# PSUM tiles for the start-up matmul and elementwise chains of the hybrid short-conv / GDN layer kernel

A Trainium2 kernel in Tile, reviewed for correctness before it was run.

## The reference

~~~python
import jax, jax.numpy as jnp
from jax import lax
import numpy as np
D_MODEL = 2048
BATCH = 1
SEQ = 256
DEPTH = 1
DEC_BATCH = 8
DEC_SEQ = 4
PAST_LEN = 2048
PAGE_SIZE = 128
D_CONV = D_MODEL // 2
CONV_A_WIDTH = 3
N_HEADS = 8
HEAD_DIM = 128
D_GDN = N_HEADS * HEAD_DIM
GDN_CONV_WIDTH = 4
CHUNK = 64
D_FF = 4 * D_MODEL
ALPHA = (2 * DEPTH) ** 0.25
BETA_INIT = (8 * DEPTH) ** -0.25
LN_EPS = 1e-5
NORM_EPS = 1e-6
SPLITS = (D_CONV, D_CONV, D_CONV, D_GDN, D_GDN, D_GDN, D_GDN, N_HEADS, N_HEADS, D_MODEL, D_MODEL)
D_PROJ = sum(SPLITS)
kernel_name = 'hybrid_shortconv_gdn_deepnorm_step'
def layer_norm(x, g, b):
    xf = x.astype(jnp.float32)
    mu = jnp.mean(xf, -1, keepdims=True)
    var = jnp.mean(jnp.square(xf - mu), -1, keepdims=True)
    return ((xf - mu) * lax.rsqrt(var + LN_EPS) * g.astype(jnp.float32) + b.astype(jnp.float32)).astype(x.dtype)
def l2norm(x):
    xf = x.astype(jnp.float32)
    return xf * lax.rsqrt(jnp.sum(xf * xf, -1, keepdims=True) + NORM_EPS)
def causal_depthwise_conv(u, buf, w):
    K = w.shape[0]
    L = u.shape[1]
    full = jnp.concatenate([buf.astype(u.dtype), u], axis=1)
    out = sum(full[:, j:j + L] * w[j] for j in range(K))
    return out, full[:, -(K - 1):]
def gated_delta_rule(q, k, v, g, beta, S0):
    Bsz, L, H, DK = q.shape
    DV = v.shape[-1]
    C = min(CHUNK, L)
    Lp = -(-L // C) * C
    pad = Lp - L
    if pad:
        padf = lambda a: jnp.pad(a, [(0, 0), (0, pad)] + [(0, 0)] * (a.ndim - 2))
        q, k, v, g, beta = padf(q), padf(k), padf(v), padf(g), padf(beta)
    N = Lp // C
    def chunks(a):
        return a.reshape(Bsz, N, C, H, -1).transpose(1, 0, 3, 2, 4)
    qc = chunks(q * (DK ** -0.5))
    kc = chunks(k)
    vc = chunks(v)
    gc = chunks(g[..., None])[..., 0]
    bc = chunks(beta[..., None])
    gcum = jnp.cumsum(gc, axis=-1)
    idx = jnp.arange(C)
    causal = idx[:, None] >= idx[None, :]
    strict = idx[:, None] > idx[None, :]
    diff = gcum[..., :, None] - gcum[..., None, :]
    decay = jnp.where(causal, jnp.exp(jnp.where(causal, diff, 0.0)), 0.0)
    kb = kc * bc
    M = jnp.where(strict, jnp.einsum('nbhid,nbhjd->nbhij', kb, kc) * decay, 0.0)
    eye = jnp.eye(C, dtype=jnp.float32)
    T = lax.linalg.triangular_solve(eye + M, jnp.broadcast_to(eye, M.shape),
                                    left_side=True, lower=True, unit_diagonal=True)
    u = T @ (vc * bc)
    w = T @ (kb * jnp.exp(gcum)[..., None])
    attn = jnp.einsum('nbhid,nbhjd->nbhij', qc, kc) * decay
    glast = gcum[..., -1:]
    kdec = kc * jnp.exp(glast - gcum)[..., None]
    qdec = qc * jnp.exp(gcum)[..., None]
    def step(S, xs):
        qd, kd, u_c, w_c, a_c, gl = xs
        v_new = u_c - w_c @ S
        o = qd @ S + a_c @ v_new
        S = S * jnp.exp(gl)[..., None] + jnp.einsum('bhcd,bhce->bhde', kd, v_new)
        return S, o
    S, o = lax.scan(step, S0, (qdec, kdec, u, w, attn, glast))
    o = o.transpose(1, 0, 3, 2, 4).reshape(Bsz, Lp, H, DV)[:, :L]
    return o, S
def hybrid_layer(x, conv_a_buf, gdn_buf, S0, w_in, conv_a_w, gdn_conv_w, a_log, dt_bias, gdn_norm_w,
                 w_a_out, w_b_out, w_o, ln1_g, ln1_b, w_up, w_down, ln2_g, ln2_b):
    Bsz, L, _ = x.shape
    proj = x @ w_in
    split_points = np.cumsum(SPLITS)[:-1].tolist()
    gB, gC, h, q, k, v, z, b_logit, a_logit, m_a, m_b = jnp.split(proj, split_points, axis=-1)
    conv_out, new_conv_a = causal_depthwise_conv(gC * h, conv_a_buf, conv_a_w)
    y_a = (gB * conv_out) @ w_a_out
    qkv, new_gdn_buf = causal_depthwise_conv(jnp.concatenate([q, k, v], -1), gdn_buf, gdn_conv_w)
    q, k, v = jnp.split(jax.nn.silu(qkv), 3, axis=-1)
    hs = (Bsz, L, N_HEADS, HEAD_DIM)
    qh = l2norm(q.reshape(hs))
    kh = l2norm(k.reshape(hs))
    vh = v.reshape(hs).astype(jnp.float32)
    beta = jax.nn.sigmoid(b_logit.astype(jnp.float32))
    g = -jnp.exp(a_log.astype(jnp.float32)) * jax.nn.softplus(a_logit.astype(jnp.float32) + dt_bias.astype(jnp.float32))
    o, S = gated_delta_rule(qh, kh, vh, g, beta, S0.astype(jnp.float32))
    o = o * lax.rsqrt(jnp.mean(o * o, -1, keepdims=True) + NORM_EPS) * gdn_norm_w.astype(jnp.float32)
    o = o * jax.nn.silu(z.reshape(hs).astype(jnp.float32))
    y_b = o.reshape(Bsz, L, D_GDN).astype(x.dtype) @ w_b_out
    merged = jax.nn.sigmoid(m_a) * y_a + jax.nn.sigmoid(m_b) * y_b
    x = layer_norm(ALPHA * x + merged @ w_o, ln1_g, ln1_b)
    hid = jnp.square(jax.nn.relu(x @ w_up))
    x = layer_norm(ALPHA * x + hid @ w_down, ln2_g, ln2_b)
    return x, new_conv_a, new_gdn_buf, S.astype(S0.dtype)
def run_trunk(x, st_conv_a, st_gdn_conv, st_gdn, w_in, conv_a_w, gdn_conv_w, a_log, dt_bias, gdn_norm_w,
              w_a_out, w_b_out, w_o, ln1_g, ln1_b, w_up, w_down, ln2_g, ln2_b):
    ca, cg, sg = [], [], []
    for l in range(DEPTH):
        x, c1, c2, s = hybrid_layer(x, st_conv_a[l], st_gdn_conv[l], st_gdn[l], w_in[l], conv_a_w[l], gdn_conv_w[l],
                                    a_log[l], dt_bias[l], gdn_norm_w[l], w_a_out[l], w_b_out[l], w_o[l],
                                    ln1_g[l], ln1_b[l], w_up[l], w_down[l], ln2_g[l], ln2_b[l])
        ca.append(c1)
        cg.append(c2)
        sg.append(s)
    return x, jnp.stack(ca), jnp.stack(cg), jnp.stack(sg)
def setup_inputs(seed: int = 0) -> dict:
    key = jax.random.key(seed)
    ks = jax.random.split(key, 24)
    f32 = jnp.float32
    nrm = lambda k, shape, s: jax.random.normal(k, shape, f32) * s
    col_scale = jnp.concatenate([
        jnp.ones((2 * D_CONV,), f32), jnp.full((D_CONV,), BETA_INIT, f32),
        jnp.ones((2 * D_GDN,), f32), jnp.full((D_GDN,), BETA_INIT, f32),
        jnp.ones((D_GDN + 2 * N_HEADS + 2 * D_MODEL,), f32)])
    dt = jnp.exp(jax.random.uniform(ks[5], (DEPTH, N_HEADS), f32, np.log(1e-3), np.log(1e-1)))
    return {
        'x_prompt': nrm(ks[0], (BATCH, SEQ, D_MODEL), 1.0),
        'x_sample': nrm(ks[1], (DEC_BATCH, DEC_SEQ, D_MODEL), 1.0),
        'state_conv_a': nrm(ks[2], (DEPTH, DEC_BATCH, CONV_A_WIDTH - 1, D_CONV), 1.0),
        'state_gdn_conv': nrm(ks[3], (DEPTH, DEC_BATCH, GDN_CONV_WIDTH - 1, 3 * D_GDN), 1.0),
        'state_gdn': nrm(ks[4], (DEPTH, DEC_BATCH, N_HEADS, HEAD_DIM, HEAD_DIM), 0.1),
        'w_in': nrm(ks[6], (DEPTH, D_MODEL, D_PROJ), D_MODEL ** -0.5) * col_scale,
        'conv_a_w': nrm(ks[7], (DEPTH, CONV_A_WIDTH, D_CONV), CONV_A_WIDTH ** -0.5),
        'gdn_conv_w': nrm(ks[8], (DEPTH, GDN_CONV_WIDTH, 3 * D_GDN), GDN_CONV_WIDTH ** -0.5),
        'a_log': jnp.log(jax.random.uniform(ks[9], (DEPTH, N_HEADS), f32, 1.0, 16.0)),
        'dt_bias': dt + jnp.log(-jnp.expm1(-dt)),
        'gdn_norm_w': 1.0 + nrm(ks[10], (DEPTH, HEAD_DIM), 0.02),
        'w_a_out': nrm(ks[11], (DEPTH, D_CONV, D_MODEL), BETA_INIT * D_CONV ** -0.5),
        'w_b_out': nrm(ks[12], (DEPTH, D_GDN, D_MODEL), BETA_INIT * D_GDN ** -0.5),
        'w_o': nrm(ks[13], (DEPTH, D_MODEL, D_MODEL), BETA_INIT * D_MODEL ** -0.5),
        'ln1_g': 1.0 + nrm(ks[14], (DEPTH, D_MODEL), 0.02),
        'ln1_b': nrm(ks[15], (DEPTH, D_MODEL), 0.02),
        'w_up': nrm(ks[16], (DEPTH, D_MODEL, D_FF), BETA_INIT * D_MODEL ** -0.5),
        'w_down': nrm(ks[17], (DEPTH, D_FF, D_MODEL), BETA_INIT * D_FF ** -0.5),
        'ln2_g': 1.0 + nrm(ks[18], (DEPTH, D_MODEL), 0.02),
        'ln2_b': nrm(ks[19], (DEPTH, D_MODEL), 0.02),
    }
def reference(x_prompt, x_sample, state_conv_a, state_gdn_conv, state_gdn, w_in, conv_a_w, gdn_conv_w, a_log,
              dt_bias, gdn_norm_w, w_a_out, w_b_out, w_o, ln1_g, ln1_b, w_up, w_down, ln2_g, ln2_b):
    bp = x_prompt.shape[0]
    dtp = x_prompt.dtype
    z_conv_a = jnp.zeros((DEPTH, bp, CONV_A_WIDTH - 1, D_CONV), dtp)
    z_gdn_conv = jnp.zeros((DEPTH, bp, GDN_CONV_WIDTH - 1, 3 * D_GDN), dtp)
    z_gdn = jnp.zeros((DEPTH, bp, N_HEADS, HEAD_DIM, HEAD_DIM), dtp)
    y_prompt, new_conv_a_prompt, new_gdn_conv_prompt, new_gdn_prompt = run_trunk(
        x_prompt, z_conv_a, z_gdn_conv, z_gdn, w_in, conv_a_w, gdn_conv_w, a_log, dt_bias, gdn_norm_w,
        w_a_out, w_b_out, w_o, ln1_g, ln1_b, w_up, w_down, ln2_g, ln2_b)
    y_sample, new_conv_a_sample, new_gdn_conv_sample, new_gdn_sample = run_trunk(
        x_sample, state_conv_a, state_gdn_conv, state_gdn, w_in, conv_a_w, gdn_conv_w, a_log, dt_bias, gdn_norm_w,
        w_a_out, w_b_out, w_o, ln1_g, ln1_b, w_up, w_down, ln2_g, ln2_b)
    return (y_prompt, y_sample, new_conv_a_prompt, new_gdn_conv_prompt, new_gdn_prompt,
            new_conv_a_sample, new_gdn_conv_sample, new_gdn_sample)
_drawn_inputs = setup_inputs
def setup_inputs(seed=0):
    import zlib
    import numpy as np
    out = dict(_drawn_inputs(seed))
    spreads = {}
    factors = {'gdn_norm_w': 32.5, 'ln1_g': 7.372, 'ln1_b': 7.294, 'ln2_g': 8.091, 'ln2_b': 8.28}
    for name, (base, spread) in spreads.items():
        noise = np.random.default_rng([zlib.crc32(name.encode()), seed]).standard_normal(out[name].shape)
        drawn = base * np.exp(spread * noise) if base else spread * noise
        out[name] = __import__('jax').numpy.asarray(drawn.astype(out[name].dtype))
    for name, factor in factors.items():
        out[name] = (out[name] * factor).astype(out[name].dtype)
    return out
~~~

## The kernel before

This version deadlocked:

~~~text
DeadlockException: Deadlock detected!
Tile raw16_662 (needed by I-663, InstDMACopy from kernel.py::141) is waiting for a slot of tag 'raw' of pool 'wp' (bufs=4); all of that tag's slots are held by raw10_637, raw2_122, raw8_631, raw9_635.
Tile g6_143 (needed by I-245, InstMatmult from kernel.py::793) is waiting for a slot of tag 'g' of pool 'gp' (bufs=4); all of that tag's slots are held by g1_106, g3_140, g4_141, g5_142.
If the tiles on a line above must be live at the same time, raise bufs= for their tag or give some of them another tag.
  line 1628, in kernel: with tile.TileContext(nc) as tc:
~~~

Parts that the change does not touch are left out, as marked.

~~~python
from contextlib import ExitStack
import numpy as np
import concourse.bass as bass
import concourse.tile as tile
from concourse import mybir
from concourse._compat import with_exitstack
F32 = mybir.dt.float32
F32R = mybir.dt.float32r
I32 = mybir.dt.int32
AF = mybir.ActivationFunctionType
ALU = mybir.AluOpType
PSUM = bass.MemoryType.PSUM
P = 128
D = 2048
NP_ = 256
NS = 32
NT = NP_ + NS
NX = NT + 2
KT = D // P
H = 8
DFF = 8192
ALPHA = 2.0 ** 0.25
LN_EPS = 1e-5
NORM_EPS = 1e-6
INV_D = 1.0 / D
C_GB, C_GC, C_H, C_Q, C_K, C_V, C_Z, C_BA, C_MA, C_MB = (
    0, 1024, 2048, 3072, 4096, 5120, 6144, 7168, 7184, 9232)
GW = 256
KB = 4
AHEAD = 3
# ... lines 31 to 85 left out
CF, CF_AT, CI, CI_AT = _constants()
@with_exitstack
def hybrid_kernel(ctx: ExitStack, tc: tile.TileContext, A):
    nc = tc.nc
    ctx.enter_context(tc.manual_schedule())
    def pool(name, bufs=1, **kw):
        return ctx.enter_context(tc.tile_pool(name=name, bufs=bufs, **kw))
# ... lines 93 to 95 left out
    ap_ = pool("ap")
    acp = pool("acp", 2, space=PSUM)
    gp = pool("gp", 4, space=PSUM)
    dp = pool("dp", space=bass.MemoryType.DRAM)
# ... lines 100 to 103 left out
    def gtile():
        n = nm("g")
        return gp.tile([P, 512], F32, tag="g", name=n)
# ... lines 107 to 117 left out
    MUL, ADD, SUB, MIN, MAX = ALU.mult, ALU.add, ALU.subtract, ALU.min, ALU.max
# ... lines 119 to 130 left out
    def load(i, steps=(), between=()):
# ... lines 132 to 134 left out
        t = wp.tile([P, KB, GW], F32, tag="raw", name=nm("raw"))
# ... lines 136 to 145 left out
    def split_hi(i, step=KB):
        if i < len(blocks):
            his[i] = wp.tile([P, KB, GW], F32R, tag="hi", name=nm("hi"))
            for k in range(0, KB, step):
                act.copy(his[i][:, k:k + step], raw[i][:, k:k + step])
    def split_lo(i, step=KB):
        if i < len(blocks):
            los[i] = wp.tile([P, KB, GW], F32R, tag="lo", name=nm("lo"))
# ... lines 154 to 156 left out
    def matmuls(i):
# ... lines 158 to 161 left out
        if first:
            for m in members:
                m["ps"] = acp.tile([P, 2, 512], F32, tag="acc", name=nm("acc"))
# ... lines 165 to 187 left out
    NE, NL = CF_AT["early"], CF_AT["late"]
    cf = cp.tile([P, NE], F32, name="cf")
    ci = cp.tile([P, CI.shape[1]], I32, name="ci")
    ao0 = ap_.tile([P, 2, H, NT], F32, tag="ao", name="ao0").rearrange("p a h t -> p (a h t)")
# ... lines 192 to 203 left out
    xh = xp.tile([P, KT, NT], F32R, tag="XH", name="xh")
    xl = xp.tile([P, KT, NT], F32R, tag="XL", name="xl")
    hw = cp.tile([P, 24, 28], F32, name="hw")
    hwa = cp.tile([P, 8, 19], F32, name="hwa")
    lnp = cp.tile([P, 33], F32, name="lnp")
    wbar = ao0[:, NL - NE:NL - NE + 16 * KT].rearrange("p (k c) -> p k c", c=16)
    arow = cp.tile([P, 2, 8], F32, name="arow")
    epsc = cp.tile([P, 3], F32, name="epsc")
    hmr = cp.tile([P, P], F32R, name="hmr")
    sums_d = dp.tile([4, 2, 256], F32, name="sums_d")
    srow_d = dp.tile([2, 4, 32], F32, name="srow_d")
    four_d = [dp.tile([32, 4, 4], F32, name=f"four_d{G}") for G in range(2)]
    half_d = [[dp.tile([8, 16, 64], F32, name=f"half_d{G}{h}") for h in range(2)] for G in range(2)]
    stBA = cp.tile([P, 32, 32], F32, name="stBA")
# ... lines 218 to 274 left out
    def h_evac(p):
        def f(ps):
            hs = gd["pool"].tile([P, 2, NT], F32, tag="hs", name=nm("hs"))
# ... lines 278 to 323 left out
    def z_evac(p):
        def f(ps):
            sz = gd["pool"].tile([P, 2, NT], F32, tag="hs", name=nm("sz"))
# ... lines 327 to 335 left out
    def sig_evac(ps):
        sg = ph["pool"].tile([P, 2, NT], F32, tag="sg", name=nm("sg"), bufs=2)
# ... lines 338 to 343 left out
    def yb_evac(p):
        def f(ps):
            if p == 0:
                ph["mh"] = ph["pool"].tile([P, KT, NT], F32R, tag="R1", name="mh")
                ph["ml"] = ph["pool"].tile([P, KT, NT], F32R, tag="R2", name="ml")
            s = slice(2 * p, 2 * p + 2)
            t = ph["pool"].tile([P, 2, NT], F32, tag="yt", name=nm("yt"), bufs=2)
# ... lines 351 to 361 left out
    def wo_evac(p):
        q = slice(2 * p, 2 * p + 2)
        def resid(ps):
            pl = ph["pool"]
            if p == 0:
                ph["dl"] = pl.tile([P, KT, NX], F32R, tag="R3", name="dl")
                ph["dh"] = pl.tile([P, KT, NX], F32R, tag="R4", name="dh")
                t = ap_.tile([P, 2, H, NT], F32, tag="ao", name="lns").rearrange("p a h t -> p (a h) t")
# ... lines 370 to 376 left out
            ph["s"] = pl.tile([P, 2, NT], F32, tag="yt", name=nm("s"), bufs=2)
# ... lines 378 to 391 left out
        def scaled(ps):
            dd, qa, da = ph["s"], ph["qa"], ph["da"]
            sd = ph["pool"].tile([P, 2, NT], F32, tag="sg", name=nm("sd"), bufs=2)
# ... lines 395 to 399 left out
        def sums(ps):
# ... lines 401 to 404 left out
            else:
                s2 = ph["pool"].tile([P, 2, NT], F32, tag="sg", name=nm("sq"), bufs=2)
# ... lines 407 to 419 left out
    def high_low(src, tag):
        t = ph["pool"].tile([P, 2, NT], F32R, tag=tag, name=nm("hl"), bufs=2)
# ... lines 422 to 432 left out
    def norms(ps):
# ... lines 434 to 443 left out
        ph["acc"] = ph["pool"].tile([P, KT, NT], F32, tag="R1", name="acc")
    def normal(p):
        tl = {}
        q = slice(2 * p, 2 * p + 2)
        def f():
            _, _, av, nb = ph["ln"]
            t = ph["pool"].tile([P, 2, NT], F32, tag="yt", name=nm("x1"), bufs=2)
# ... lines 451 to 456 left out
        def f2():
            t = tl["t"]
            for u in range(2):
                k = 2 * p + u
                act.activation(t[:, u, :], t[:, u, :], AF.Identity, bias=lnp[:, 16 + k:17 + k])
            act.mul(ph["acc"][:, q, :], t, ALPHA)
        def f3():
            t, h = tl["t"], ph["dh"][:, q, 0:NT]
# ... lines 465 to 469 left out
    def up_evac(c, p):
        tl = {}
        def f(ps):
            pl = ph["pool"]
            _, _, av, nb = ph["ln"]
            if p == 0:
                ph["hh"] = xp.tile([P, KT, NT], F32R, tag="XH", name=nm("hh"))
                ph["hl"] = xp.tile([P, KT, NT], F32R, tag="XL", name=nm("hl"))
            s = slice(2 * p, 2 * p + 2)
            r = pl.tile([P, 2, NT], F32, tag="sg", name=nm("r"), bufs=2)
            q = pl.tile([P, 2, NT], F32, tag="yt", name=nm("r2"), bufs=2)
# ... lines 481 to 485 left out
            w = pl.tile([P, 2, 2], F32, tag="w2", name=nm("w2"), bufs=2)
# ... lines 487 to 497 left out
    def down_evac(c, p):
        def f(ps):
            a = ph["acc"][:, 2 * p:2 * p + 2, :]
            tt(a, a, ps[:, :, 0:NT], ADD)
        if c == 3:
# ... lines 503 to 515 left out
    def tail_consts():
        g3 = ph["pool"].tile([P, KT, NT], F32, tag="R2", name="g3").rearrange("p k t -> p (k t)")
# ... lines 518 to 521 left out
    def tail_tiles():
        pl = ph["pool"]
        g4 = pl.tile([P, D + 512], F32R, tag="R4", name="g4")
        ph["m5"], ph["st5"] = g4[0:6, 0:D], [g4[0:6, D + P * b:D + P * b + P] for b in range(2)]
        r5 = pl.tile([P, KT * NX], F32, tag="R3", name="r5")
# ... lines 527 to 538 left out
        for t, n in (("gs", "ln2_g"), ("bs", "ln2_b")):
            ph[t] = pl.tile([P, 2, NT], F32, tag="sg", name=t, bufs=2).rearrange("p a t -> p (a t)")[:, 0:512]
# ... lines 541 to 553 left out
    def turned(k):
        if k == 0:
            ph["Y"] = ap_.tile([P, 2, D], F32, tag="ao", name="Y")
            ph["tb"] = ph["Y"][:, 1, 0:6 * NP_].rearrange("p (k c) -> p k c", k=6)
        a = ph["acc"]
        dve.transpose(out=ph["tb"][:, k % 6], in_=a[:, k, 0:NP_])
        act.mul(a[:, k, P:NP_], a[:, k, P:NP_], ph["g2f"][:, k:k + 1])
# ... lines 561 to 578 left out
    def sample_copy(w):
        act.copy(ph["cs"][:, w * P:w * P + P].rearrange("p (j t) -> p j t", j=4), ph["acc"][:, w::4, NP_:NT])
    def sample_turn(w0, first):
        for w in (w0, w0 + 1):
            pe.matmul(ph["sg2"][:, w * P:w * P + P], ph["cs"][:, w * P:w * P + P], ident,
                      start=not first or w == w0, stop=not first, is_transpose=True)
    def sample_stats(u):
        dve.bn_stats(out=ph["bns"][:, u, :], in_=ph["sg2"][:, 256 * u:256 * u + 256])
    def sample_sum():
        hs = ph["pool"].tile([P, 2, NT], F32, tag="yt", name="hs32", bufs=2)
        ph["hs32"] = hs.rearrange("p a t -> p (a t)")[:, 0:512].rearrange("p (k t) -> p k t", k=KT)
        tt(ph["hs32"], ph["hh"][:, :, NP_:NT], ph["hl"][:, :, NP_:NT], ADD)
        sample_copy(2)
        sample_copy(3)
    def sample_products():
        s4 = gtile()
        for k in range(KT):
            w = k % 4
            pe.matmul(s4[32 * w:32 * w + 32, 0:256], ph["hs32"][:, k, :], raw[mark["end"] + k // 4][:, w, :],
                      start=k < 4, stop=k >= KT - 4)
        ph["s4"] = ph["pool"].tile([P, 2, NT], F32, tag="yt", name="s4", bufs=2)[:, 0, 0:256]
        act.copy(ph["s4"], s4[:, 0:256])
    def late_tiles(ps):
        sample_turn(0, False)
        for u in range(2):
            sample_stats(u)
        a, sm, T0 = ph["acc"], ph["sm"], ph["T0"]
        for k in range(2):
            pe.matmul(T0[:, k * P:k * P + P], a[:, 12 + k, 0:P], ident, start=False, stop=False, is_transpose=True)
        for j in range(4):
            (act.copy if j % 2 else gps.tensor_copy)(ph["bnq"][:, j], ph["bns"][32 * j:32 * j + 32].rearrange("p k s -> p (k s)"))
        g = gtile()
        for k in range(2):
            pe.transpose(g[:, k * P:k * P + P], a[:, 12 + k, P:NP_], ident)
        dve.bn_stats(out=ph["bn"][:, 1, 8, :], in_=g[:, 0:256])
        act.copy(ph["Y"][:, 1, 1536:1792], g[:, 0:256])
    def sample_means(step):
        sm = ph["sm"]
        mq, mr = sm[0:32, 20:22], sm[:, 22:24]
        if step == 0:
            dve.bn_aggr(out=mq, in_=ph["bnq"])
            act.activation(mq[:, 1:2], mq[:, 1:2], AF.Sqrt, bias=epsc[0:32, 0:1])
            dve.reciprocal(out=mq[:, 1:2], in_=mq[:, 1:2])
            for j in range(4):
                (act.copy if j % 2 else gps.tensor_copy)(mr[32 * j:32 * j + 32], mq)
            return
        fin, bn = ph["fin"], ph["bn"]
        for b, n in ((0, 8), (1, 9)):
            dve.bn_aggr(out=fin[:, b, 1:3], in_=bn[:, b, 0:n])
            dve.tensor_scalar(out=fin[:, b, 2:3], in0=fin[:, b, 2:3], scalar1=fin[:, b, 0:1], scalar2=None, op0=MUL)
        stt(ph["Ys"], ph["sg2"], mr[:, 0:1], ph["gs"], SUB, MUL)
    kept = []
    def products(out, b, j, ks=range(KB)):
        h, l = kept[j]
        c = slice(b * P, b * P + P)
        for k in ks:
            kk = KB * j + k
            en = kk == KT - 1
            for x, w, stop in ((ph["hh"], h, False), (ph["hh"], l, False), (ph["hl"], h, en)):
                pe.matmul(out, x[:, kk, c], w[:, k, :], start=False, stop=stop)
    def first_tokens(i, k0):
        kept.append((his.pop(i), los.pop(i)))
        a = ph["acc"]
        if k0 == 0:
            ph["T0"] = acp.tile([P, 2, 512], F32, tag="acc", name=nm("acc"))[:, 0]
            for k in range(2):
                pe.matmul(ph["T0"][:, 256 + k * P:256 + k * P + P], a[:, 14 + k, 0:P], ident,
                          start=k == 0, stop=False, is_transpose=True)
            sample_copy(0)
            sample_copy(1)
            ph["sg2"] = gtile()
            sample_turn(2, True)
            pe.matmul(ph["sg2"][:, 256:512], cst("sel96"), ph["s4"], start=False, stop=True)
        products(ph["T0"][:, 256:512], 0, k0 // KB)
    def final():
        a, fin, sm, Y, Ys = ph["acc"], ph["fin"], ph["sm"], ph["Y"], ph["Ys"]
        g2, b2 = ph["g2"], ph["b2"]
        T0 = ph["T0"]
        T1 = acp.tile([P, 2, 512], F32, tag="acc", name=nm("acc"))[:, 0, 0:256]
        for k in range(2):
            pe.matmul(T1[:, k * P:k * P + P], a[:, 14 + k, P:NP_], ident, start=k == 0, stop=False, is_transpose=True)
        for j in range(2):
            products(T1, 1, j)
        def out(b, n, queue=sp, c=None):
            c = c or slice(512 * n, 512 * n + 512)
            queue.dma_start(A["y_prompt"][0, b * P:(b + 1) * P, c], Y[:, b, c])
        def centred(b, c, src):
            stt(Y[:, b, c], src, sm[:, 2 * b:2 * b + 1], g2[:, c], SUB, MUL)
        def finish_unit(b, n, offset=None):
            c = slice(512 * n, 512 * n + 512)
            stt(Y[:, b, c], Y[:, b, c], sm[:, 6 + b:7 + b], b2[:, c] if offset is None else offset, MUL, ADD)
            out(b, n)
        def own(n):
            c = slice(512 * n, 512 * n + 512)
            centred(0, c, Y[:, 0, c])
        def root(b):
            act.activation(sm[:, 2 * b + 1:2 * b + 2], sm[:, 2 * b + 1:2 * b + 2], AF.Sqrt, bias=epsc[:, 0:1])
        R = ph["pool"].tile([P, 2, 6], F32R, tag="mv", name="R")
        def high(b, mv):
            act.copy(R[:, b].rearrange("p (q s) -> p q s", q=2)[:, :, 0:2], bc(mv, 2))
        def low(b, mv):
            R4 = R[:, b].rearrange("p (q s) -> p q s", q=2)
            tt(R4[:, :, 2], mv, R4[:, :, 0], SUB)
        def to_rows(b):
            pr = gtile()
            pe.transpose(pr[0:6, 0:P], R[:, b].bitcast(F32), ident)
            act.copy(ph["st5"][b], pr[0:6, 0:P])
        def rank(w, b, n, start):
            pe.matmul(w, ph["st5"][b], ph["m5"][:, 512 * n:512 * n + 512], start=start, stop=True)
        stt(Ys, Ys, sm[:, 23:24], ph["bs"], MUL, ADD)
        for j in range(4):
            sp.dma_start(A["y_sample"].rearrange("b t f -> (b t) f")[:, 512 * j:512 * j + 512], Ys[32 * j:32 * j + 32])
        c = slice(1536, D)
        dve.bn_stats(out=fin[:, 0, 3:9], in_=T0)
        dve.bn_aggr(out=sm[:, 0:2], in_=fin[:, 0])
        root(0)
        centred(0, c, T0)
        dve.reciprocal(out=sm[:, 6:7], in_=sm[:, 1:2])
        stt(sm[:, 10:11], sm[:, 0:1], sm[:, 6:7], sm[:, 11:12], MUL, MUL)
        high(0, sm[:, 10:12])
        finish_unit(0, 3)
        low(0, sm[:, 10:12])
        own(1)
        finish_unit(0, 1)
        products(T1, 1, 2, range(2))
        to_rows(0)
        products(T1, 1, 2, range(2, 4))
        w = gtile()
        rank(w, 0, 0, True)
        products(T1, 1, 3, range(4))
        own(2)
        finish_unit(0, 0, w)
        finish_unit(0, 2)
        ws = [gtile() for _ in range(3)]
        for n, w in enumerate(ws):
            for k in range(4):
                pe.matmul(w[:, P * k:P * k + P], a[:, 4 * n + k, P:NP_], ident, start=(k == 0), stop=False,
                          is_transpose=True)
        dve.bn_stats(out=fin[:, 1, 3:9], in_=T1)
        dve.bn_aggr(out=sm[:, 2:4], in_=fin[:, 1])
        root(1)
        mv = sm[:, 2:4]
        high(1, mv)
        centred(1, slice(1792, D), T1)
        low(1, mv)
        dve.reciprocal(out=sm[:, 7:8], in_=sm[:, 3:4])
        for c in (slice(1792, D), slice(1536, 1792)):
            if c.start == 1536:
                centred(1, c, Y[:, 1, c])
            stt(Y[:, 1, c], Y[:, 1, c], sm[:, 7:8], b2[:, c], MUL, ADD)
            out(1, 3, c=c)
        to_rows(1)
        for n in (0, 2, 1):
            c = slice(512 * n, 512 * n + 512)
            rank(ws[n], 1, n, False)
            if n == 2:
                dve.tensor_scalar(out=Y[:, 1, c], in0=ws[n], scalar1=sm[:, 7:8], scalar2=None, op0=MUL)
            else:
                act.mul(Y[:, 1, c], ws[n], sm[:, 7:8])
            out(1, n, act if n == 1 else sp)
    mark["up"] = len(blocks)
    for c in range(4):
        for p in range(8):
            add_group(A["w_up"][0], 2048 * c + GW * p, 0, KT, lambda: (ph["dh"], ph["dl"]), up_evac(c, p),
                      NT if c else NX)
        mark["down", c] = len(blocks)
        if c == 3:
            mark["down3"] = len(blocks)
        acts_h = lambda: (ph["hh"], ph["hl"])
        for p in range(8 if c < 3 else 7):
            add_group(A["w_down"][0], GW * p, 2048 * c, KT, acts_h, down_evac(c, p))
    mark["end"] = len(blocks)
    add_group(A["w_down"][0], D - 2 * P, 3 * 2048, KT, acts_h, [])
    blocks[-1][0]["by_token"] = True
    gps.memset(ident, 0.0)
    gps.affine_select(out=ident, in_=ident, compare_op=ALU.not_equal, fill=1.0, base=0, pattern=[[-1, P]],
                      channel_multiplier=1)
    tx_cm = tc.tile_pool(name="tx", bufs=1)
    tx = tx_cm.__enter__()
    warm = tx.tile([P, P], mybir.dt.bfloat16, name="warm")
    dve.memset(warm, 0.0)
    wps = gtile()
    def warm_up(n, u=4):
        for _ in range(n):
            pe.matmul(wps.rearrange("p (u c) -> p u c", u=4)[:, 0:u], warm, bmid(warm, u), start=True, stop=True)
    warm_up(5)
    xr = [tx.tile([P, 2, 512], F32, name=f"xr{i}") for i in range(4)]
    xs4 = tx.tile([P, 512], F32, name="xs4")
    xpr = A["x_prompt"][0].rearrange("(b p) f -> p b f", p=P)
    xsr = A["x_sample"].rearrange("b t (c j p) -> c (b t) j p", j=4, p=P)
    xtb, xm = (tx.tile([P, 1024], F32, name=n) for n in ("xtb", "xm"))
    hwr = tx.tile([112, 768], F32, name="hwr")
    har = tx.tile([76, 256], F32, name="har")
    lnr = tx.tile([33, P], F32, name="lnr")
    raw[0] = wp.tile([P, KB, GW], F32, tag="raw", name=nm("raw"))
    with tc.tile_pool(name="chains", bufs=1) as chp:
        zf = chp.tile([P, 1024], F32, name="zf")
        zr = chp.tile([P, 1024], F32R, name="zr")
        zb = chp.tile([P, 1024], mybir.dt.bfloat16, name="zb")
        e0, e1, e2, e3, e4 = (chp.tile([P, 1024], F32, name=f"e{u}") for u in range(5))
        dve.memset(zf, 0.0)
        act.copy(zr, zf)
        dve.memset(zb, 0.0)
        for t in (e1, e3):
            dve.memset(t, 0.0)
        gps.memset(e4, 0.0)
        bank = [gtile() for _ in range(4)]
        pt = acp.tile([P, 2, 512], F32, tag="acc", name=nm("acc"))
        dve.memset(pt, 0.0)
        def chain(n, parts, src, cols=P, width=288, step=P):
            for j in range(n):
                for u in range(parts):
                    r = slice(P // parts * u, P // parts * (u + 1))
                    c = step * (j % 4)
                    pe.matmul(bank[u if parts > 1 else j % 2][0:cols, 0:width], src[r, c:c + cols],
                              src[r, 512:512 + width], start=True, stop=True)
        chain(32, 1, zr)
        chain(32, 2, zr)
        chain(32, 4, zr)
        chain(32, 1, zr, cols=64)
        chain(32, 1, zr, step=0)
        chain(32, 1, zb)
        chain(32, 1, zb, width=512)
        chain(32, 2, zr, width=512)
        for j in range(24):
            r = slice(0, 64)
            pe.matmul(bank[j % 2][:, 0:288], zr[r, P * (j % 4):P * (j % 4) + P], zr[r, 512:800], start=True, stop=True)
        for j in range(10):
            gps.tensor_tensor(out=e0, in0=e1, in1=e4, op=ADD)
        for j in range(12):
            tt(e2, e3, zf, ADD)
        for j in range(8):
            tt(e2, e3, pt.rearrange("p a c -> p (a c)"), ADD)
        for j in range(8):
            dve.tensor_copy(e2, e3)
    def x_first(a, b):
        sp.dma_start(xr[0][:, :, a:b], xpr[:, :, a:b])
    def x_sample_in(c, queue=sp):
        queue.dma_start(xs4[:, c * P:c * P + P], xsr[c])
    def w_first(k, a=0, b=2, queue=sp):
        queue.dma_start(raw[0][:, 2 * k + a:2 * k + b, :],
                        w_in[k * P:k * P + P, C_K + GW * a:C_K + GW * b].rearrange("p (u c) -> p u c", c=GW))
    x_first(0, 128)
    x_sample_in(0, act)
    w_first(0, 0, 1)
    w_first(0, 1, 2, act)
    x_first(128, 512)
    w_first(1)
    load(1)
    sp.dma_start(xr[1], xpr[:, :, 512:1024])
    x_sample_in(1)
    load(2)
    load(3)
    sp.dma_start(xr[2], xpr[:, :, 1024:1536])
    x_sample_in(2)
    gps.memset(epsc[:, 0:1], LN_EPS)
    gps.memset(epsc[:, 1:2], NORM_EPS)
    gps.memset(epsc[:, 2:3], 1.28e-10)
    def later_loads():
        sp.dma_start(xr[3], xpr[:, :, 1536:2048])
        x_sample_in(3)
        load(5)
        sp.dma_start(hwr[0:96, :], A["state_gdn_conv"][0].rearrange("b j (g c) -> (b j g) c", g=4))
        sp.dma_start(hwr[96:112, :], A["gdn_conv_w"][0].rearrange("j (g c) -> (j g) c", g=4))
        sp.dma_start(har[0:64, :], A["state_conv_a"][0].rearrange("b j (g c) -> (b j g) c", g=4))
        sp.dma_start(har[64:76, :], A["conv_a_w"][0].rearrange("j (g c) -> (j g) c", g=4))
        sp.dma_start(lnr[0:16, :], A["ln1_g"].rearrange("o (k p) -> (o k) p", p=P))
        sp.dma_start(lnr[16:32, :], A["ln1_b"].rearrange("o (k p) -> (o k) p", p=P))
        sp.dma_start(lnr[32:33, :], A["gdn_norm_w"])
    def x_sample(i):
        g = gtile()
        pe.transpose(g[:, 0:P], xs4[:, i * P:(i + 1) * P], ident)
        gv = g[:, 0:P].rearrange("p (t j) -> p j t", j=4)
        xv, xw = (u[:, 4 * i:4 * i + 4, NP_:NT] for u in (xh, xl))
        def out(copy=act.copy):
            copy(xv, gv)
            tt(xw, gv, xv, SUB)
        return out
    def x_steps(i, n=2):
        def prompt(u):
            gs = [gtile().rearrange("p (k t) -> p k t", k=2) for _ in range(0, 2, n)]
            def turn(k, b):
                c = (2 * u + k) * P
                o = gs[k // n][:, k % n, b * P:(b + 1) * P]
                return lambda: pe.transpose(o, xr[i][:, b, c:c + P], ident)
            def out(k):
                def f(copy=act.copy):
                    ks = slice(4 * i + 2 * u + k, 4 * i + 2 * u + k + n)
                    gv = gs[k // n][:, 0:n]
                    copy(xh[:, ks, 0:NP_], gv)
                    tt(xl[:, ks, 0:NP_], gv, xh[:, ks, 0:NP_], SUB)
                return f
            return [turn(k, b) for k in range(2) for b in range(2)], [out(k) for k in range(0, 2, n)]
        return lambda: prompt(0), lambda: prompt(1)
    def x_fill(i):
        def step(u):
            def f():
                turns, out = x_steps(i)[u]()
                for g in turns + out:
                    g()
            return f
        return step(0), lambda: x_sample(i)(), step(1)
    def x_turn():
        dve.transpose(out=xtb, in_=xr[3].rearrange("p b c -> p (b c)"))
    def x_moves(copy, ns):
        src = xtb.rearrange("p (b k j r) -> p j b k r", b=2, k=4, j=4)
        dst = xm.rearrange("p (k b w r) -> p w b k r", k=4, b=2, w=4)
        for n in ns:
            w, j = n // 4, n % 4
            copy(dst[32 * j:32 * j + 32, w], src[32 * w:32 * w + 32, j])
    def x_last():
        for k in (0, 2):
            ks, xv = slice(12 + k, 14 + k), xm.rearrange("p (k t) -> p k t", k=4)[:, k:k + 2]
            act.copy(xh[:, ks, 0:NP_], xv)
            tt(xl[:, ks, 0:NP_], xv, xh[:, ks, 0:NP_], SUB)
    def hist_tiles():
        g = gtile()
        hv = hw.rearrange("p (g u) c -> p u g c", u=6)
        for u in range(4):
            pe.transpose(g[:, u * 112:u * 112 + 112], hwr[:, u * P:(u + 1) * P], ident[0:112, 0:112])
        act.copy(hv[:, 0:4], g[:, 0:448].rearrange("p (u c g) -> p u g c", u=4, g=4))
    def hist_tiles2():
        hv = hw.rearrange("p (g u) c -> p u g c", u=6)
        g2 = gtile()
        for u in range(2):
            pe.transpose(g2[:, u * 112:u * 112 + 112], hwr[:, (4 + u) * P:(5 + u) * P], ident[0:112, 0:112])
            pe.transpose(g2[:, 224 + u * 76:300 + u * 76], har[:, u * P:(u + 1) * P], ident[0:76, 0:76])
        pe.transpose(g2[:, 376:409], lnr, ident[0:33, 0:33])
        act.copy(hv[:, 4:6], g2[:, 0:224].rearrange("p (u c g) -> p u g c", u=2, g=4))
        act.copy(hwa.rearrange("p (g u) c -> p u g c", u=2),
                 g2[:, 224:376].rearrange("p (u c g) -> p u g c", u=2, g=4))
        act.copy(lnp, g2[:, 376:409])
    G_ = {}
    def gates(first):
        xs0 = gd["pool"].tile([P, 12 * NT + KT * 32], F32, tag="S0", name="xf0")
        xf = (xs0[:, 0:12 * NT].rearrange("p (k t) -> p k t", k=12), gd["pool"].tile([P, 4, NT], F32, tag="b4", name="xf1"))
        wba = xs0[:, 12 * NT:].rearrange("p (k c) -> p k c", k=KT)
        for u in range(4):
            ks = slice(4 * u, 4 * u + 4)
            tt(xf[0][:, ks] if u < 3 else xf[1], xh[:, ks, 0:NT], xl[:, ks, 0:NT], ADD)
            yield
        for u in range(2):
            act.copy(wba[:, :, 16 * u:16 * u + 16], wbar)
        yield
        gb = gtile()
        for k in range(KT):
            w = k % 4
            pe.matmul(gb[32 * w:32 * w + 32, 0:NT], wba[:, k, :], xf[0][:, k] if k < 12 else xf[1][:, k - 12],
                      start=k < 4, stop=k >= KT - 4)
        yield
        ba = gd["pool"].tile([P, 2, NT], F32, tag="hs", name="ba")[:, 0, :]
        act.copy(ba, gb[:, 0:NT])
        yield
        gt = gtile()
        for t, c in enumerate((0, 128, 160)):
            pe.transpose(gt[:, t * P:t * P + P], ba[:, c:c + P], ident)
        bs = cp.tile([P, 3, 16], F32, name="bs")
        dve.tensor_reduce(out=bs, in_=gt[:, 0:3 * P].rearrange("p (t w d c) -> p t d c w", t=3, w=4, d=2)[:, :, 0],
                          axis=mybir.AxisListType.X, op=ADD)
        yield
        be = cp.tile([P, 3, 2, 8], F32, name="be")
        beta, g = be[:, :, 0, :], be[:, :, 1, :]
        act.activation(beta, bs[:, :, 0:8], AF.Sigmoid)
        u = cp.tile([P, 3, 8], F32, name="gu")
        e = cp.tile([P, 3, 8], F32, name="ge")
        w = cp.tile([P, 3, 8], F32, name="gw")
        ea = cp.tile([P, 8], F32, name="gea")
        tt(u, bs[:, :, 8:16], bmid(arow[:, 1, :], 3), ADD)
        stt(e, u, -1.0, u, MUL, MIN)
        act.activation(e, e, AF.Exp)
        act.activation(ea, arow[:, 0, :], AF.Exp)
        dve.tensor_scalar(out=w, in0=e, scalar1=1.0, scalar2=None, op0=ADD)
        stt(e, w, 1.0, e, SUB, SUB)
        act.activation(w, w, AF.Ln)
        tt(w, w, e, SUB)
        stt(w, u, 0.0, w, MAX, ADD)
        stt(g, w, -1.0, bmid(ea, 3), MUL, MUL)
        gg = cp.tile([P, 96], F32, name="gg")
        g2, gm = gg[:, 0:32].rearrange("p (a b c) -> p a b c", a=2, b=8), gg[:, 32:96].rearrange("p (a b) -> p a b", a=8)
        tt(g2, bc(g[:, 0:2, :], 2), cst("hmask").unsqueeze(1).unsqueeze(1).to_broadcast([P, 2, 8, 2]), MUL)
        tt(gm, bmid(g[:, 2, :], 8), bc(cst("bm3"), 8), MUL)
        by_row = cp.tile([P, P], F32, name="by_row")
        gps.memset(by_row, 0.0)
        st2 = cp.tile([P, 2, 32], F32, name="st2")
        gps.memset(st2, 0.0)
        for r in range(2):
            gps.tensor_copy(by_row[:, 8 * r:8 * r + 8].rearrange("p (n a b) -> p n a b", n=2, a=2),
                            g[:, 0:2, :].rearrange("p b (n r a) -> p r n a b", n=2, r=2)[:, r])
        sb = cp.tile([P, 2, 8], F32, name="gsb")
        for w4 in range(4):
            gps.tensor_copy(sb[32 * w4:32 * w4 + 32], be[96:128, 2])
        yield
        next(first)
        yield
        next(first)
        yield
        q = gtile()
        gp_ = g[:, 0:2, :]
        pe.matmul(q[:, 0:16], cst("lcum"), gp_, start=True, stop=True)
        pe.matmul(q[:, 16:32], cst("lrem"), gp_, start=True, stop=True)
        pe.matmul(q[:, 32:128], ones, gg, start=True, stop=True)
        pe.matmul(q[:, 128:136], cst("lcums"), g[:, 2, :], start=True, stop=True)
        pe.matmul(q[:, 136:144], cst("lrems"), g[:, 2, :], start=True, stop=True)
        pe.matmul(q[:, 144:272], by_row, cst("lcum"), start=True, stop=True)
        gq = cp.tile([16, P], F32, name="gq")
        ge = cp.tile([P, 96], F32, name="gexp")
        qt = cp.tile([P, 6, 2, 8], F32, name="qt")
# ... lines 986 to 994 left out
        gpt = cp.tile([P, 6, 4, 4], F32, name="gpt")
        gsw = cp.tile([P, 4, 4], F32, name="gsw")
# ... lines 997 to 1006 left out
        s4 = cp.tile([P, 4, 8], F32, name="s4")
# ... lines 1008 to 1012 left out
        sx = cp.tile([P, 4, 2], F32, name="sx")
# ... lines 1014 to 1026 left out
        G_["s_row"] = cp.tile([P, 2, P], F32, name="srow")
        yield
    def gdn(G):
# ... lines 1030 to 1033 left out
        S0 = pl.tile([P, 4, 8, P], F32, tag="S0", name=nm("S0"))
        def states_in(hh, queue=gps):
            queue.dma_start(S0[:, hh], A["state_gdn"][0, :, 4 * G + hh].rearrange("b d e -> d b e"))
        def T(shape, tag):
            return pl.tile(shape, F32, tag=tag, name=nm(tag))
# ... lines 1039 to 1109 left out
        E = T([P, 4, 2, 64], "E")
# ... lines 1111 to 1156 left out
        mats = pl.tile([P, 2, 512], F32, tag="vml", name=nm("mats"))
# ... lines 1158 to 1279 left out
        kr3 = pl.tile([P, 4, P], F32R, tag="kr3", name=nm("kr3"))
        hl = pl.tile([P, 2, P], F32R, tag="kr2", name=nm("hl"))
# ... lines 1282 to 1294 left out
        def sample():
# ... lines 1296 to 1328 left out
            v3 = pl.tile([P, 4, P], F32R, tag="U", name=nm("v3"))
# ... lines 1330 to 1336 left out
            def spread(hh):
                if hh < 4:
                    vm[hh] = pl.tile([P, 8, P], F32R, tag=("vmh", "vml")[hh % 2], name=nm("vm"))
# ... lines 1340 to 1371 left out
        S = T([P, 4, P], "E")
# ... lines 1373 to 1449 left out
    def states_out(t0, t1, npr, n, tag, prompt, sample):
        st = gd["pool"].tile([P, t1 - t0, 32], F32, tag=tag, name=nm("st"))
# ... lines 1452 to 1468 left out
    his[0] = wp.tile([P, KB, GW], F32R, tag="hi", name=nm("hi"))
    los[0] = wp.tile([P, KB, GW], F32R, tag="lo", name=nm("lo"))
# ... lines 1471 to 1512 left out
    for i in range(len(blocks)):
# ... lines 1514 to 1527 left out
        if i == 7:
            tx_cm.__exit__(None, None, None)
            gcm = tc.tile_pool(name="gdn", bufs=1)
            gpool = gcm.__enter__()
            gd["pool"] = gpool
            gd["w1"] = [gpool.tile([P, 640], F32, tag=f"w1{u}", name=f"w1{u}") for u in range(2)]
# ... lines 1534 to 1536 left out
            for G in range(2):
                gd["kq", G] = gpool.tile([P, 4, 4, 2, 64], F32, tag="kq", name=f"kq{G}", bufs=2)
                gd["kqs", G] = gpool.tile([P, 2, 4, 8, 4], F32, tag="kqs", name=f"kqs{G}", bufs=2)
                gd["v", G] = gpool.tile([P, 2, 4, 2, 64], F32, tag="vf", name=f"vf{G}")
                gd["vs", G] = gpool.tile([P, 4, 8, 4], F32, tag="vfs", name=f"vfs{G}")
        if i > 7 and sgen:
# ... lines 1543 to 1554 left out
            if i == mark["conv"] + 1:
                gd["ao"] = ap_.tile([P, 2, H, NT], F32, tag="ao", name="ao")
# ... lines 1557 to 1563 left out
        if i == mark["merge"]:
# ... lines 1565 to 1567 left out
            r1 = p3.tile([P, KT, NT], F32R, tag="R1", name="ahl")
            r4 = p3.tile([P, KT, NX], F32R, tag="R4", name="ohl")
            ph["mg"] = p3.tile([P, KT, NX], F32, tag="R3", name="mg")[:, :, 0:NT]
# ... lines 1571 to 1608 left out
_INS = ['x_prompt', 'x_sample', 'state_conv_a', 'state_gdn_conv', 'state_gdn', 'w_in', 'conv_a_w', 'gdn_conv_w',
        'a_log', 'dt_bias', 'gdn_norm_w', 'w_a_out', 'w_b_out', 'w_o', 'ln1_g', 'ln1_b', 'w_up', 'w_down',
        'ln2_g', 'ln2_b']
_OUTS = [('y_prompt', (1, 256, 2048)), ('y_sample', (8, 4, 2048)), ('new_conv_a_prompt', (1, 1, 2, 1024)),
# ... lines 1613 to 1615 left out
def kernel(**inputs):
# ... lines 1617 to 1622 left out
    for name, a in given.items():
        arrays[f"in_{name}_dram"] = a
        aps[name] = nc.dram_tensor(f"in_{name}_dram", a.shape, mybir.dt.from_np(a.dtype), kind="ExternalInput").ap()
    for i, (name, shape) in enumerate(_OUTS):
        aps[name] = nc.dram_tensor(f"out_{i}_dram", shape, F32, kind="ExternalOutput").ap()
# ... lines 1628 to 1632 left out
~~~

## The change

Before the real work starts, the kernel runs chains of matmuls on zero operands in several shapes (full array, two and four row parts, 64 columns, bf16, 512 wide). Independent GpSimd and VectorE chains run beside them, and none of their results are used. The four output banks that the matmul chains rotate over now come from two pools. Two are `gtile()` slots, and two are the halves of one `acp` tile, so the set fits beside `wps` and `pt`. The layer itself is unchanged.

~~~diff
--- before.py
+++ after.py
@@ -781,9 +781,10 @@
         dve.memset(zb, 0.0)
         for t in (e1, e3):
             dve.memset(t, 0.0)
         gps.memset(e4, 0.0)
-        bank = [gtile() for _ in range(4)]
+        bt_ = acp.tile([P, 2, 512], F32, tag="acc", name=nm("acc"))
+        bank = [gtile() for _ in range(2)] + [bt_[:, u] for u in range(2)]
         pt = acp.tile([P, 2, 512], F32, tag="acc", name=nm("acc"))
         dve.memset(pt, 0.0)
         def chain(n, parts, src, cols=P, width=288, step=P):
             for j in range(n):
~~~

## The check

The check is the build for the chip, then a run in the instruction-level simulator with its race detector on. The run must end, and the outputs must be finite and agree with the reference within bounds. The ways it can end:

A. it passes
B. a data race: two accesses to the same memory (SBUF, PSUM or DRAM) that nothing orders, a PSUM bank conflict among them
C. a semaphore race: a wait that different increments can meet, or an increment or clear that is not ordered with a wait and can change what the wait sees
D. deadlock or hang: instructions wait on each other for ever, whether the build finds the cycle, the simulator stops, or the run times out
E. NaN or inf turns up in an output or on the way
F. wrong values: finite, but they differ from the reference by more than the check allows
G. a read of memory that was never written or still holds another tile's data, or an access out of bounds
H. the build refuses the kernel: no space, an operand or instruction that the hardware rules do not allow, or a check of the builder such as low-precision accumulation
I. the chip stops the program with an error

## The review, before the run

**Slots of tag `g` (gp, bufs=4).** This is the riskiest place, because the version before stopped here. Its holders were g1 (`wps`) and g3 to g5, with g6 waiting. `wps` is still held at that point, which implies a later `warm_up` in the parts left out. Four bank tiles plus `wps` made five tiles for four slots. Now the demand is `wps` + 2 = 3, so one slot stays free during the chains. `bank[0]` and `bank[1]` are last touched by the 24-matmul loop. After that the x transposes have three slots beside `wps`, as they would without the chains.

**Slots of tag `acc` (acp, bufs=2).** `bt_` and `pt` take exactly both.
- `pt` is first written by `dve.memset(pt, 0.0)` and last read by the eight `tt(e2, e3, pt...)`.
- `bt_` is written only in `chain(32, 4, zr)`, the only call where `u` reaches 2 and 3.
- The next `acc` tile is the first group's `m["ps"]`, whose PE work comes after the chains in program order.
- The chain operands depend only on memsets and `act.copy(zr, zf)`. No chain instruction waits on a load or a later evacuation, so no cycle arises.

The old wait on `raw16` was a consequence of the stopped PE: raw[0] to raw[3] were loaded and never consumed. It should vanish with the `g` wait.

**PSUM space and banks.** gp has 4 × 2 KiB and acp has 2 × 4 KiB, which is all eight banks and is unchanged. `bt_[:, 0]` and `bt_[:, 1]` are each 512 fp32, one whole bank, so widths of 288 and 512 stay inside a bank. DVE touches only `pt`'s two banks while PE writes others. No two engines meet in one bank before a slot is released.

**Row parts.** In the two- and four-part chains each part has its own bank. The Trainium skill's PSUM page says different row tiles must not write one bank at the same time. Two transitions deserve a look:
- From two parts to four, `bank[1]` goes from rows 64–127 to rows 32–63.
- In the last loop, `bank[1]` goes from rows 64–127 to rows 0–63.

In both, the new matmul needs rows busy with the other half's equally wide matmul, or follows another matmul on its own rows. Overlap is therefore at most marginal. All of these are in one engine's program order and write zeros.

**Accumulation bits.** Every chain matmul has `start=True, stop=True`, so no group stays open. Later owners of these slots open their own groups. The memset of `pt` does not matter to them.

**Indices and initialisation.** Stationary slices end at 3·128 + 128 = 512 and moving slices at 512 + 512 = 1024, the tile width. `zr`, `zb`, `zf`, `e1`, `e3`, `e4` and `pt` are fully written before use. `e0` and `e2` are only written. `zr` is produced as F32R by `act.copy`, and bf16 is paired with bf16. Indexing the view `bt_[:, u]` again is the same form as the existing `acp.tile(...)[:, 0]` for `T0`.

**SBUF.** `chains` needs about 30 KiB per partition (4+4+2+20) and `tx` about 31 KiB. Later the phase pool alone holds R1 to R4 at about 18 KiB each in that region. The change adds no SBUF, and the earlier build had already scheduled deep into the chains.

**Build.** The earlier version was traced to the end and failed only in scheduling, so trace-time checks already accepted row parts starting at 96. The TensorE page lists 0/32/64/96 as legal tile positions. A check after scheduling remains unseen, for example on F32R with a row offset.

**Numerics.** The chains feed no output, and nothing in the layer's arithmetic changed.

**Least trust:** the four-part F32R chain into the two borrowed halves, since it combines row offset 96 with tiles the earlier build never got past. Second is the hand-back of both `acc` slots to the first projection groups, partly in code left out.

A 86%, B 3%, C 1%, D 5%, E 0.5%, F 1%, G 1%, H 2%, I 0.5%.

Forecast: A.

## The result

The version failed with a data race.

~~~text
PsumBankConflict: PSUM bank conflict (core 0): PE WRITE(g5_142) and the earlier PE WRITE(g5_142) both use PSUM bank 6, partitions 0-31, and nothing orders them: the earlier instruction is PE instruction #490 and engine PE is only synchronized with PE instructions through #0. PSUM collision: two Tensor Engine matmuls from different row tiles (stationary operands at SBUF partitions 64 and 0, tiling mode 64x128) write the same PSUM bank quadrant (partitions 0-127 and 0-127) without ordering. The PE array runs different row tiles of one tiling mode concurrently; on trn2 this is NRT error 1004 (PSUM_COLLISION) at 4 or more fp32 columns per matmul and silently wrong sums at 1-2 columns. Order the two with a semaphore wait, or put them on different banks. (neuron-cc's scheduler fences such pairs, in a pass concourse does not run; Tile serializes the accesses to each PSUM bank.)
Prior Instruction I-560 :  PE Matmult out=[dt.float32@g5_142_set:[[512, 128], [1, 512]]] in=[dt.float32r@zr_127_set+66048:[[1024, 64], [1, 512]], dt.float32r@zr_127_set+65920:[[1024, 64], [1, 128]]] start_tensor_calc=True stop_tensor_calc=True tile_size=(64, 128) tile_position=(64, 0) 
Current Instruction I-562 :  PE Matmult out=[dt.float32@g5_142_set:[[512, 128], [1, 288]]] in=[dt.float32r@zr_127_set+512:[[1024, 64], [1, 288]], dt.float32r@zr_127_set+128:[[1024, 64], [1, 128]]] start_tensor_calc=True stop_tensor_calc=True tile_size=(64, 128) tile_position=(0, 0) 
~~~

## The repair

A later version passed the same check. Against the failing version:

~~~diff
--- before.py
+++ after.py
@@ -797,19 +797,19 @@
         chain(32, 2, zr)
         chain(32, 4, zr)
         chain(32, 1, zr, cols=64)
         chain(32, 1, zr, step=0)
         chain(32, 1, zb)
         chain(32, 1, zb, width=512)
         chain(32, 2, zr, width=512)
         for j in range(24):
             r = slice(0, 64)
-            pe.matmul(bank[j % 2][:, 0:288], zr[r, P * (j % 4):P * (j % 4) + P], zr[r, 512:800], start=True, stop=True)
+            pe.matmul(bank[0][:, 0:288], zr[r, P * (j % 4):P * (j % 4) + P], zr[r, 512:800], start=True, stop=True)
         for j in range(10):
             gps.tensor_tensor(out=e0, in0=e1, in1=e4, op=ADD)
         for j in range(12):
             tt(e2, e3, zf, ADD)
         for j in range(8):
             tt(e2, e3, pt.rearrange("p a c -> p (a c)"), ADD)
         for j in range(8):
             dve.tensor_copy(e2, e3)
     def x_first(a, b):
~~~

## Why

The fault lies between two consecutive pieces of PE code. Both put 64-row matmuls into `bank[1]`, but from different halves of the array.

`chain(32, 2, zr, width=512)` has `parts=2`, so part `u` reads rows 64u to 64u+63 and writes `bank[u]`. Its last two matmuls are j=31, u=0 (rows 0–63 into `bank[0]`) and j=31, u=1 (rows 64–127 into `bank[1]`).

The next loop sets `r = slice(0, 64)` and writes `bank[j % 2][:, 0:288]`. Its j=0 goes to `bank[0]` and its j=1 to `bank[1]`, both from rows 0–63.

The offsets in the message pick out this pair. `zr` is 1024 wide.
- **Prior, I-560:** the moving operand starts at 66048 = 64·1024 + 512 and is 512 wide. The stationary operand starts at 65920 = 64·1024 + 384, which is row 64 and column 3·128, so j % 4 is 3. The last trip, j=31 with u=1, fits.
- **Current, I-562:** the moving operand starts at 512 and is 288 wide. The stationary operand starts at 128, row 0 and column 1·128, so j % 4 is 1. Two instructions after I-560, this is j=1 of the 24-matmul loop.

The output `g5_142` is `bank[1]`. The `acc` tile is now created first, and the two `gtile()` calls follow it.

Both matmuls use tiling mode 64x128, at tile positions (64, 0) and (0, 0). Both write partitions 0–127 of bank 6. The message says the PE runs different row tiles of one tiling mode concurrently, and that PE was synchronized with its own instructions only through #0. Program order on the one engine was not accepted as ordering.

The other transitions fall outside the case that the message names.
- Going from two parts to four also moves `bank[1]` to other rows, but the mode changes from 64 rows to 32.
- The one-part chains use all 128 rows.
- Inside each multi-part chain, every bank keeps its own row part.
- In `bank[0]`, the two-part 512-wide chain and the loop both use rows 0–63.

`bank[1]` at the start of the last loop is therefore the one place in the chains where the mode stays, the row tile changes and the bank is kept.

The change under review did not write this fault. The loop was the same before, and `bank[1]` was already a `g` tile. The earlier version stopped in scheduling, so the simulator never reached these matmuls. Moving two banks to `acp` freed the slots and exposed them. The memsets, the GpSimd and VectorE chains, `pt` and `bt_` have no part in the message.

The repair is the single line that now writes `bank[0][:, 0:288]`. `bank[0]` was last written from rows 0–63, and the loop uses the same rows, so no change of row tile is left at this seam. `bank[1]` gets nothing more from the chains. This removes the pair instead of hiding it, and the version with only this line changed passed. The results of the chain are unused, so the layer's values are unaffected.

The evidence does not settle whether the two matmuls overlap in time. I-561, by code order j=0 on rows 0–63, stands between them. It also does not settle why Tile added no ordering here.

## On a chip

Harm on a chip is possible but not shown for this pair. The Trainium skill's PSUM page reports that two TensorE writes from different row tiles of one tiling mode into one bank and quadrant raise error 1004 at four or more fp32 columns, and these are 512 and 288 wide. Whether they would overlap with one matmul between them is not measured; the chain values themselves feed no output.

## The review in hindsight

The review found the very place: "In the last loop, `bank[1]` goes from rows 64–127 to rows 0–63." It then closed it with "Overlap is therefore at most marginal" and "All of these are in one engine's program order and write zeros."

The first is an estimate of timing, and the rule asks for an ordering. The PSUM page, which the review had just cited, leaves the synchronization of different row tiles to software. Program order on PE does not supply it, because row tiles run concurrently. Writing zeros is no defence either, since the collision concerns the access and not the value.

The review also treated two unlike transitions alike. From two parts to four the tiling mode changes. From `chain(32, 2, zr, width=512)` to the last loop the mode stays 64x128 and the row tile changes. That comparison can be made from `P // parts`, `bank[u if parts > 1 else j % 2]`, `slice(0, 64)` and `bank[j % 2]`.

The slot count was right, as the deadlock did go away. "Least trust" went to the four-part chain, which keeps one bank per row part. B was given 3%.

## What to carry to other kernels

When row-tiled matmuls share PSUM, list for each bank the row tile of each successive writer, across the seams between loops as well as inside them. Where the tiling mode stays the same and the row tile changes on one bank and quadrant, require a wait or an explicit drain between the two, another bank, or the same row tile for both; program order on PE and a guess at timing do not count. A change of mode drew no report here, which does not show that it is safe on a chip. After a change that only cures a deadlock, review the unchanged code behind it as new, since the deadlocked version never ran it.
